# A change to a kernel

A Trainium2 kernel in raw Bass. Each change is traced through the code before it is run; then its result is given, and at the end why.

## The inputs

From the reference program:

~~~python
D_MODEL = 1024
BATCH = 1
SEQ = 1024
DEPTH = 2
N_MIXERS = 3
EPS = 1e-6
D_FF = 4 * D_MODEL
MLSTM_HEADS = 4
MLSTM_DV = D_MODEL // MLSTM_HEADS
MLSTM_DQK = MLSTM_DV // 2
MLSTM_CHUNK = 128
GATE_SOFTCAP = 15.0
MLSTM_QK = MLSTM_HEADS * MLSTM_DQK
MLSTM_IN = 2 * MLSTM_QK + 2 * D_MODEL + 2 * MLSTM_HEADS
DIFF_HEADS = 8
DIFF_DH = D_MODEL // (2 * DIFF_HEADS)
DIFF_DV = 2 * DIFF_DH
Q_BLOCK = 128
ROPE_THETA = 10000.0
SSD_INNER = 2 * D_MODEL
SSD_HEADDIM = 64
SSD_HEADS = SSD_INNER // SSD_HEADDIM
SSD_GROUPS = 8
SSD_STATE = 128
SSD_CONV = 4
SSD_CHUNK = 128
SSD_BC = SSD_GROUPS * SSD_STATE
SSD_CONV_DIM = SSD_INNER + 2 * SSD_BC
SSD_IN = SSD_INNER + SSD_CONV_DIM + SSD_HEADS
kernel_name = 'hybrid_mlstm_diffattn_ssd_trunk'
~~~

The reference program's inputs, by name, type and shape:

~~~text
x: float32 [1, 1024, 1024]
ln_mix: float32 [2, 1024]
ln_mlp: float32 [2, 1024]
w_up: float32 [2, 1024, 4096]
w_down: float32 [2, 4096, 1024]
ln_f: float32 [1024]
mlstm_w_in: float32 [1, 1024, 3080]
mlstm_b_gate: float32 [1, 8]
mlstm_norm: float32 [1, 1024]
mlstm_w_out: float32 [1, 1024, 1024]
diff_w_in: float32 [1, 1024, 3072]
diff_lam: float32 [1, 4, 64]
diff_norm: float32 [1, 128]
diff_w_out: float32 [1, 1024, 1024]
ssd_w_in: float32 [0, 1024, 6176]
ssd_conv_w: float32 [0, 4, 4096]
ssd_conv_b: float32 [0, 4096]
ssd_dt_bias: float32 [0, 32]
ssd_A_log: float32 [0, 32]
ssd_D: float32 [0, 32]
ssd_norm: float32 [0, 2048]
ssd_w_out: float32 [0, 2048, 1024]
~~~

## The kernel

This version passes the check below. Parts that the changes do not touch are left out, as marked.

~~~python
import math
import concourse.bass as bass
from concourse import mybir
from contextlib import ExitStack
import numpy as np
D = 1024
S = 1024
P = 128
NT = D // P
HALF = S // 2
NB = S // P
DFF = 4 * D
MH = 4
MV = D // MH
MQ = MV // 2
AH = 8
EPS = 1e-6
CAP = 15.0
NEG = -1e30
BATCHES = [-(-(m + 1) // 3) for m in range(NB)]
BEFORE = [sum(BATCHES[:m]) for m in range(NB)]
BATCH = sum(BATCHES)
# ... lines 23 to 30 left out
class Chain:
    def __init__(self, engine, sem):
        self.engine, self.sem, self.base, self.n = engine, sem, 0, 0
    def link(self, ins):
        ins.then_inc(self.sem, 1)
        self.n += 1
        self.engine.wait_ge(self.sem, self.base + self.n)
    def turn(self, start, index, per):
# ... lines 39 to 44 stand in the diff
    ALU, ACT, AX = mybir.AluOpType, mybir.ActivationFunctionType, mybir.AxisListType
    ds = bass.ds
    G_GATE = 0
    G_MIX = [1, 1 + 24 + 8 + 64]
    G_OUT = [g + 24 for g in G_MIX]
    G_MLP = [g + 8 for g in G_OUT]
# ... lines 51 to 53 left out
    with ExitStack() as ctx:
        def sem(name):
            return ctx.enter_context(nc.semaphore(name))
        def sb(name, shape, dt=f32, stack=ctx):
            return stack.enter_context(nc.sbuf_tensor(name, shape, dt))
        h = sb("h", [P, NT, S])
        rstd_bc = sb("rstd_bc", [P, 2, HALF])
        acc = sb("acc", [P, 2, HALF])
        relu = sb("relu", [P, 2, HALF])
        sq = sb("sq", [P, 2, HALF])
        ident = sb("ident", [P, P])
        ones = sb("ones", [P, P])
# ... lines 66 to 69 left out
        again = sb("again", [P, 2])
        gbias = sb("gbias", [36, 2])
        small = sb("small", [P, 12, NB])
        rstd = sb("rstd", [P, NB])
# ... lines 74 to 79 stand in the diff
        w_lo = sb("w_lo", [P, 2, NT, P], f32r)
        with ExitStack() as s:
            fin = sb("fin", [P, NT, S], stack=s)
            fout = sb("fout", [P, NT, D], stack=s)
        act_hi = sb("act_hi", [P, NT, S], f32r)
        act_lo = sb("act_lo", [P, NT, S], f32r)
# ... lines 86 to 112 stand in the diff
            at = sb("at", [P, NB, P], stack=s)
        hid_hi = sb("hid_hi", [P, NT, S], f32r)
# ... lines 115 to 127 stand in the diff
        aps = ctx.enter_context(nc.psum_tensor("aps", [P, 4, HALF], f32))
        mps = ctx.enter_context(nc.psum_tensor("mps", [P, 2, HALF], f32))
        const_ld, cs_ld = sem("const_ld"), sem("cs_ld")
        gate_ld = sem("gate_ld")
        x_ld = sem("x_ld")
        w_ld = [sem("w_ld0"), sem("w_ld1")]
        w_split = sem("w_split")
        const_ok = sem("const_ok")
        half_done = sem("half_done")
        evac = sem("evac")
# ... lines 138 to 145 left out
        spilled, reloaded = sem("spilled"), sem("reloaded")
        dve_chain, act_chain, pool_chain = sem("dve_chain"), sem("act_chain"), sem("pool_chain")
        lam_sums, lam_exp = sem("lam_sums"), sem("lam_exp")
        gate_act, gate_dve = sem("gate_act"), sem("gate_dve")
        gt_done, gates_ready = sem("gt_done"), sem("gates_ready")
        rowsel_ready, rb_done, nm_ready = sem("rowsel_ready"), sem("rb_done"), sem("nm_ready")
        sig_ready = sem("sig_ready")
        a_done, v_ready, e_ready, p_ready = sem("a_done"), sem("v_ready"), sem("e_ready"), sem("p_ready")
# ... lines 154 to 160 stand in the diff
        pv_done, o_out = sem("pv_done"), sem("o_out")
        oms_ready, ors_ready, on_ready = sem("oms_ready"), sem("ors_ready"), sem("on_ready")
        oy_done, oy_out = sem("oy_done"), sem("oy_out")
        ft_done, f_out, out_st = sem("ft_done"), sem("f_out"), sem("out_st")
# ... lines 165 to 275 left out
        def _(pe):
            def half_panel(g, slot, half, hi, lo, ready=None, base=0, hook=None, first=False):
# ... lines 278 to 281 left out
                for k in range(NT):
# ... lines 283 to 287 left out
                    last = nc.tensor.matmul(dps[:, half], w_hi[:, slot, k], rl, start=False,
                                            stop=(k == NT - 1))
# ... lines 290 to 295 stand in the diff
                    last = nc.tensor.matmul(mps[:, 0, j:j + 1], acc[:, j // 4, (j % 4) * P:(j % 4 + 1) * P],
                                            ones[:, 0:1], start=True, stop=True)
                last.then_inc(ss_done, 1)
# ... lines 299 to 305 left out
            def first_panel(g, e, first=False):
                half_panel(g, g % 2, 0, act_hi, act_lo, act_ready, 16 * e, first=first)
                sum_squares(e)
                half_panel(g, g % 2, 1, act_hi, act_lo, act_ready, 16 * e,
                           hook=lambda: broadcast_rstd(e), first=first)
            def panels(g, slot0, n, hi, lo, ready=None, base=0, skip=0):
                for p in range(skip, n):
                    for half in range(2):
                        half_panel(g + p, (slot0 + p) % 2, half, hi, lo,
                                   ready if p == 0 else None, base)
# ... lines 316 to 339 left out
            for d in range(NT):
# ... lines 341 to 348 left out
                last.then_inc(xt_done, 1)
            first_panel(G_GATE, 0, first=True)
            def gate_transposes():
                pe.wait_ge(gate_act, 2)
                for c in range(NB):
# ... lines 354 to 367 stand in the diff
                        c, n, b = s, 8 * hd + s, s % 2
                        tok = slice(c * P, (c + 1) * P)
# ... lines 370 to 380 stand in the diff
                        pe.wait_ge(v_ready, n + 1)
                        pe.wait_ge(st_ready, 9 * hd + c + 1)
                        if c >= 2:
                            pe.wait_ge(num_out, n - 1)
                        nc.tensor.matmul(aps[:, 2 + b, 0:MV + 1], pm[:, b], vt[:, b], start=True, stop=False)
# ... lines 386 to 391 stand in the diff
                        last = nc.tensor.transpose(aps[:, 2 * j + c // 4, (c % 4) * P:(c % 4 + 1) * P],
                                                   hn[:, c, j * P:(j + 1) * P], ident[:, :])
                last.then_inc(hy_done, 1)
# ... lines 395 to 461 stand in the diff
            for n in range(NB):
                for j in range(2):
# ... lines 464 to 470 left out
        def _(act):
# ... lines 472 to 491 left out
            def rsqrt(ready, value, ms, ln, out_, done, chain):
                act.wait_ge(ready, value)
                chain.link(nc.scalar.activation(ln, ms, ACT.Ln))
                nc.scalar.activation(out_, ln, ACT.Exp, scale=-0.5).then_inc(done, 1)
# ... lines 496 to 534 left out
            act.wait_ge(evac, 2)
            ch.link(nc.scalar.activation(g_ti, g_z[0:MH], ACT.Tanh, scale=1.0 / CAP, bias=gbias[0:MH, 1:2]))
            ch.link(nc.scalar.activation(g_tf, g_z[32:32 + MH], ACT.Tanh, scale=1.0 / CAP,
                                         bias=gbias[32:32 + MH, 1:2]))
            ch.link(nc.scalar.activation(g_ex, g_tf, ACT.Exp, scale=-CAP))
            nc.scalar.activation(g_nlf, g_ex, ACT.Ln, bias=1.0)
            nc.scalar.activation(g_li, g_ti, ACT.Copy, scale=CAP).then_inc(gate_act, 1)
# ... lines 542 to 549 stand in the diff
                g = G_MIX[0] + 6 * hd
                act.wait_ge(evac, 2 * (g + 6))
                nc.scalar.activation(mo[:, :, :], mo[:, :, :], ACT.Sigmoid).then_inc(sig_ready, 1)
                act.wait_ge(nm_ready, hd + 1)
                for s in range(NB + 1):
                    if s < NB:
                        c, n, b = s, 8 * hd + s, s % 2
                        act.wait_ge(a_done, n + 1)
                        if c >= 2:
                            act.wait_ge(n_done, n - 1)
                        nc.scalar.activation(kw[:, b], aps[:, b, 0:P], ACT.Copy, scale=cols[:, 2, c, ds(hd, 1)])
                        nc.scalar.activation(vt[:, b, 0:MV], aps[:, b, P:3 * P], ACT.Copy).then_inc(v_ready, 1)
                        if c >= 2:
                            act.wait_ge(p_ready, n - 1)
                        nc.scalar.activation(em[:, b], nm[:, c // 4, (c % 4) * P:(c % 4 + 1) * P], ACT.Exp,
                                             bias=cols[:, 0, c, ds(hd, 1)]).then_inc(e_ready, 1)
                    if s >= 1:
# ... lines 567 to 573 stand in the diff
                ch.turn(MCH, hd, 1)
                mlstm_core(hd)
# ... lines 576 to 579 left out
            act.wait_ge(half_done, 2 * G_MIX[1])
            act.dma_start(cosb[:, :], cos_t).then_inc(cs_ld, 16)
# ... lines 582 to 640 stand in the diff
            norm(4)
        @block.vector
        def _(dve):
# ... lines 644 to 649 stand in the diff
                                    AX.X, ALU.add).then_inc(lam_sums, 1)
            nc.vector.tensor_scalar(gbias[0:4, 1:2], gbias[0:4, 0:1], 1.0 / CAP, None, ALU.mult)
# ... lines 652 to 667 left out
            def newton(y, xx, out_, t):
                ch.link(nc.vector.tensor_tensor(t, y, y, ALU.mult))
                ch.link(nc.vector.tensor_tensor(t, t, xx, ALU.mult))
                ch.link(nc.vector.tensor_scalar(t, t, -0.5, 1.5, ALU.mult, ALU.add))
                return nc.vector.tensor_tensor(out_, y, t, ALU.mult)
# ... lines 673 to 682 left out
            def take(g, half, dst, scale=1.0):
                dve.wait_ge(half_done, 2 * g + half + 1)
                nc.vector.scalar_tensor_tensor(dst, dps[:, half], scale, rstd_bc[:, half], ALU.mult,
                                               ALU.mult).then_inc(evac, 1)
# ... lines 687 to 739 left out
            for d in range(NT):
                dve.wait_ge(xt_done, d + 1)
                for half in range(2):
                    nc.vector.tensor_copy(h[:, d, half * HALF:(half + 1) * HALF],
                                          aps[:, 2 * (d % 2) + half]).then_inc(xt_copied, 1)
# ... lines 745 to 747 left out
            for half in range(2):
                dve.wait_ge(half_done, half + 1)
# ... lines 750 to 755 stand in the diff
            chunk = [slice(c * P, (c + 1) * P) for c in range(NB)]
            for c in range(NB):
                last = nc.vector.tensor_tensor_scan(out=g_nb[:, chunk[c]], data0=g_nlf[:, chunk[c]],
# ... lines 759 to 763 left out
            for c in range(NB):
# ... lines 765 to 767 left out
                end = slice((c + 1) * P - 1, (c + 1) * P)
                ch.link(nc.vector.tensor_tensor(mst[:, c + 1:c + 2], g_m[:, end], g_nb[:, end], ALU.subtract))
                nc.vector.tensor_scalar(g_astate[:, chunk[c]], g_m[:, chunk[c]], mst[:, c:c + 1], None,
                                        ALU.subtract)
# ... lines 772 to 797 stand in the diff
                                            mask_sl[:, :].unsqueeze(1).broadcast_to([P, 4, P]), ALU.add)
# ... lines 799 to 804 stand in the diff
                        c, n, b = s, 8 * hd + s, s % 2
# ... lines 806 to 815 stand in the diff
                        nc.vector.scalar_tensor_tensor(st[:, 1 - b], st[:, b],
# ... lines 817 to 822 stand in the diff
                ch.link(nc.vector.tensor_tensor(small[:, 7], small[:, 7],
                                                cols[:, 1, :, ds(hd, 1)].rearrange("p a b -> p (a b)"), ALU.max))
# ... lines 825 to 827 left out
                nc.vector.tensor_scalar(small[:, 4], small[:, 9], 1.0 / MV, EPS, ALU.mult,
                                        ALU.add).then_inc(hms_ready, 1)
# ... lines 830 to 837 left out
                dve.wait_ge(spilled, 16)
                for j in range(2):
                    for half in range(2):
                        cut = slice(half * HALF, (half + 1) * HALF)
# ... lines 842 to 890 stand in the diff
                        ch.link(nc.vector.reciprocal(small[:, 0, m:m + 1], small[:, 10, m:m + 1]))
                        ch.link(nc.vector.tensor_scalar(small[:, 1, m:m + 1], small[:, 0, m:m + 1],
# ... lines 893 to 925 stand in the diff
            norm(4)
            dve.wait_ge(rstd_ready, 5)
# ... lines 928 to 947 left out
~~~

## The check

Each version is built for the chip and then run in the instruction-level simulator with its race detector on. The run must end, and the outputs must be finite and agree with the reference within bounds. A version can fail by a data race, a semaphore race, a deadlock, NaN or inf, wrong values, a read of memory that it has not written, or a refusal by the build. The simulator fills memory that was never written with NaN and refuses most reads of bytes that still belong to an earlier tile.

## Change 1, to the kernel above

~~~diff
--- before.py
+++ after.py
@@ -39,6 +39,13 @@
         self.base, self.n = start + index * per, 0
     def straight(self, start):
         self.base, self.n = start, 0
+class Feed:
+    def __init__(self, do, total):
+        self.do, self.total, self.at = do, total, 0
+    def __call__(self, n):
+        end = min(self.at + n, self.total)
+        self.do(self.at, end)
+        self.at = end
 def trunk(nc, x, ln_mix, ln_mlp, w_up, w_down, ln_f, m_w_in, m_b, m_norm, m_w_out,
           a_w_in, a_lam, a_norm, a_w_out, cos_t, sin_t, out):
     f32, f32r = mybir.dt.float32, mybir.dt.float32r
@@ -74,6 +81,7 @@
         cols = sb("cols", [P, 3, NB, MH])
         lam = sb("lam", [P, 4, 64])
         lamc = sb("lamc", [P, 4])
+        mapm = sb("mapm", [P, 2])
         mst = sb("mst", [MH, NB + 1])
         w_raw = sb("w_raw", [P, 2, NT, P])
         w_hi = sb("w_hi", [P, 2, NT, P], f32r)
@@ -86,27 +94,22 @@
         with ExitStack() as s:
             x_tok = sb("x_tok", [P, NB, D], stack=s)
         with ExitStack() as s:
-            mq = sb("mq", [P, S], stack=s)
-            mk = sb("mk", [P, S], stack=s)
-            mv = sb("mv", [P, 2, S], stack=s)
+            m_next = sb("m_next", [P, 4, S], stack=s)
+            m_cur = sb("m_cur", [P, 4, S], stack=s)
             mo = sb("mo", [P, 2, S], stack=s)
             nm = sb("nm", [P, 2, HALF], stack=s)
-            sc = sb("sc", [P, 2, HALF], stack=s)
-            rows = sb("rows", [P, S], stack=s)
-            rowsel = sb("rowsel", [P, 2, HALF], stack=s)
             vt = sb("vt", [P, 2, MV + 1], stack=s)
             st = sb("st", [P, 2, MV + 1], stack=s)
             hn = sb("hn", [P, NB, MV + 1], stack=s)
-            kw = sb("kw", [P, 2, P], stack=s)
-            em = sb("em", [P, 2, P], stack=s)
-            pm = sb("pm", [P, 2, P], stack=s)
-            qs = sb("qs", [P, 2, P], stack=s)
+            cb = sb("cb", [P, 8, P], stack=s)
         with ExitStack() as s:
-            raw = sb("raw", [P, 2, S], stack=s)
+            a_next = sb("a_next", [P, 3, S], stack=s)
             swap = sb("swap", [P, S], stack=s)
-            qr = sb("qr", [P, 2, S], stack=s)
-            kr = sb("kr", [P, 2, S], stack=s)
-            vf = sb("vf", [P, 2, S], stack=s)
+            rot = sb("rot", [P, S], stack=s)
+            q_hi = sb("q_hi", [P, 2, S], f32r, stack=s)
+            q_lo = sb("q_lo", [P, 2, S], f32r, stack=s)
+            k_hi = sb("k_hi", [P, S], f32r, stack=s)
+            k_lo = sb("k_lo", [P, S], f32r, stack=s)
             cosb = sb("cosb", [P, S], stack=s)
             sinb = sb("sinb", [P, S], stack=s)
             ee = sb("ee", [P, 2, S], stack=s)
@@ -115,13 +118,17 @@
         hid_lo = sb("hid_lo", [P, NT, S], f32r)
         def flat(t):
             return t.rearrange("p a b -> p (a b)")
+        sc, rowsel, rows = sq, relu, flat(acc[:, :, :])
+        mv_cur, mk_cur, mq_cur = m_cur[:, 0:2], m_cur[:, 2], m_cur[:, 3]
+        kw, em, pm, qs = (cb[:, 2 * j:2 * j + 2] for j in range(4))
+        selrow = flat(cb[:, :, :])
         hnf = flat(hn[:, :, :])
         g_z = flat(rowsel[:, :, :])
         g_ti, g_tf, g_ex = (flat(sc[q:q + MH]) for q in (0, 32, 64))
         g_nlf, g_afloor, g_akey, g_astate = (flat(nm[q:q + MH]) for q in (0, 32, 64, 96))
         g_li, g_nb = hnf[0:MH, 0:S], hnf[0:MH, S:2 * S]
-        g_m = flat(acc[0:MH])
-        g_out = flat(relu[:, :, :])
+        g_m = m_cur[0:MH, 0]
+        g_out = m_cur[:, 1]
         vtok = relu[:, :, :].rearrange("p a b -> p (a b)").rearrange("p (n d) -> p n d", d=P)
         o8 = sq[:, :, :].rearrange("p a b -> p (a b)").rearrange("p (n d) -> p n d", d=P)
         dps = ctx.enter_context(nc.psum_tensor("dps", [P, 2, HALF], f32))
@@ -154,7 +161,8 @@
         n_done, st_ready, num_out = sem("n_done"), sem("st_ready"), sem("num_out")
         hms_ready, hrs_ready, hy_ready = sem("hms_ready"), sem("hrs_ready"), sem("hy_ready")
         hy_done, y_out = sem("hy_done"), sem("y_out")
-        swapped, rot_ready = sem("swapped"), sem("rot_ready")
+        swapped = [sem("q_swapped"), sem("k_swapped")]
+        rot_ready, qk_hi, qk_ready = sem("rot_ready"), sem("qk_hi"), sem("qk_ready")
         vt_done, vt_ready = sem("vt_done"), sem("vt_ready")
         s_done, max_ready, exp_done = sem("s_done"), sem("max_ready"), sem("exp_done")
         comb_ready, t_done, t_out = sem("comb_ready"), sem("t_done"), sem("t_out")
@@ -290,6 +298,20 @@
                     if hook and k == 3:
                         hook()
                 last.then_inc(half_done, 1)
+            def dense(g0, slot0, start, end):
+                for u in range(start, end):
+                    p, half, k = u // 16, (u // 8) % 2, u % 8
+                    g, slot = g0 + p, (slot0 + p) % 2
+                    if k == 0:
+                        if half == 0:
+                            pe.wait_ge(w_split, g + 1)
+                        pe.wait_ge(evac, 2 * g + half - 1)
+                    rh, rl = (t[:, k, half * HALF:(half + 1) * HALF] for t in (act_hi, act_lo))
+                    nc.tensor.matmul(dps[:, half], w_hi[:, slot, k], rh, start=(k == 0), stop=False)
+                    nc.tensor.matmul(dps[:, half], w_lo[:, slot, k], rh, start=False, stop=False)
+                    last = nc.tensor.matmul(dps[:, half], w_hi[:, slot, k], rl, start=False, stop=(k == NT - 1))
+                    if k == NT - 1:
+                        last.then_inc(half_done, 1)
             def sum_squares(e):
                 pe.wait_ge(act_ready, 16 * (e + 1))
                 for j in range(NB):
@@ -354,14 +376,18 @@
                     last = nc.tensor.transpose(aps[:, c // 4, (c % 4) * P:(c % 4 + 1) * P],
                                                g_out[:, c * P:(c + 1) * P], ident[:, :])
                 last.then_inc(gt_done, 1)
-            def mlstm_core(hd):
-                pe.wait_ge(rowsel_ready, hd + 1)
+            def mlstm_core(hd, feed):
+                feed(8)
+                pe.wait_ge(rowsel_ready, 2 * hd + 1)
                 for half in range(2):
-                    nc.tensor.matmul(aps[:, half], ones[0:4, :], rowsel[0:4, half], start=True, stop=True)
+                    last = nc.tensor.matmul(aps[:, half], ones[:, :], rowsel[:, half], start=True, stop=True)
+                last.then_inc(rb_done, 1)
+                pe.wait_ge(rowsel_ready, 2 * hd + 2)
                 for half in range(2):
-                    last = nc.tensor.matmul(aps[:, 2 + half], ones[32:36, :], rowsel[32:36, half],
+                    last = nc.tensor.matmul(aps[:, 2 + half], ones[:, :], selrow[:, half * HALF:(half + 1) * HALF],
                                             start=True, stop=True)
                 last.then_inc(rb_done, 1)
+                feed(4)
                 pe.wait_ge(nm_ready, hd + 1)
                 for s in range(NB + 1):
                     if s < NB:
@@ -370,11 +396,12 @@
                         if c >= 2:
                             pe.wait_ge(p_ready, n - 1)
                             pe.wait_ge(v_ready, n - 1)
-                        nc.tensor.transpose(aps[:, b, 0:P], mk[:, tok], ident[:, :])
+                        nc.tensor.transpose(aps[:, b, 0:P], mk_cur[:, tok], ident[:, :])
                         for j in range(2):
-                            nc.tensor.transpose(aps[:, b, (1 + j) * P:(2 + j) * P], mv[:, j, tok], ident[:, :])
-                        nc.tensor.matmul(aps[:, b, 3 * P:4 * P], mk[:, tok], mq[:, tok],
+                            nc.tensor.transpose(aps[:, b, (1 + j) * P:(2 + j) * P], mv_cur[:, j, tok], ident[:, :])
+                        nc.tensor.matmul(aps[:, b, 3 * P:4 * P], mk_cur[:, tok], mq_cur[:, tok],
                                          start=True, stop=True).then_inc(a_done, 1)
+                        feed(3)
                     if s >= 1:
                         c, n, b = s - 1, 8 * hd + s - 1, (s - 1) % 2
                         pe.wait_ge(p_ready, n + 1)
@@ -386,6 +413,7 @@
                         nc.tensor.matmul(aps[:, 2 + b, 0:MV + 1], qs[:, b], st[:, b], start=False, stop=True)
                         nc.tensor.matmul(mps[:, 0, 0:MV + 1], kw[:, b], vt[:, b],
                                          start=True, stop=True).then_inc(n_done, 1)
+                        feed(2 if s < NB else 6)
                 pe.wait_ge(hy_ready, hd + 1)
                 for j in range(2):
                     for c in range(NB):
@@ -395,67 +423,77 @@
             panels(G_MIX[0], G_MIX[0] % 2, 6, act_hi, act_lo)
             gate_transposes()
             with pe.Fori(0, MH - 1) as hd:
-                mlstm_core(hd)
-                panels(G_MIX[0] + 6 * (hd + 1), G_MIX[0] % 2, 6, act_hi, act_lo)
-            mlstm_core(MH - 1)
+                feed = Feed(lambda u, v: dense(G_MIX[0] + 6 * (hd + 1), G_MIX[0] % 2, u, v), 6 * 16)
+                mlstm_core(hd, feed)
+                feed(6 * 16)
+            mlstm_core(MH - 1, lambda n: None)
             out_product(0)
             mlp(0)
-            def attention_core(i):
+            def attention_core(hd, a, feed):
+                if a:
+                    pe.wait_ge(oy_out, 2 * hd)
+                pe.wait_ge(evac, 2 * (G_MIX[1] + 3 * hd + 3))
+                for n in range(NB):
+                    last = nc.tensor.transpose(mps[:, n // 4, (n % 4) * P:(n % 4 + 1) * P],
+                                               a_next[:, 2, n * P:(n + 1) * P], ident[:, :])
+                last.then_inc(vt_done, 1)
+                feed(16)
+                pe.wait_ge(qk_ready, hd + 1)
+                for s in range(NB + 1):
+                    if s < NB:
+                        m, n = s, 8 * hd + s
+                        w = max(P * (m + 1), 2 * P)
+                        for c in range(2):
+                            if m >= 1:
+                                pe.wait_ge(exp_done, 2 * (n - 1) + c + 1)
+                            rows_ = slice(m * P, (m + 1) * P)
+                            for o in range(0, w, HALF):
+                                e = max(min(w, o + HALF), o + 2 * P)
+                                to = aps[:, 2 * c + o // HALF, 0:e - o]
+                                nc.tensor.matmul(to, q_hi[:, c, rows_], k_hi[:, o:e], start=True, stop=False)
+                                nc.tensor.matmul(to, q_lo[:, c, rows_], k_hi[:, o:e], start=False, stop=False)
+                                last = nc.tensor.matmul(to, q_hi[:, c, rows_], k_lo[:, o:e],
+                                                        start=False, stop=True)
+                            last.then_inc(s_done, 1)
+                    if s >= 1:
+                        m, n = s - 1, 8 * hd + s - 1
+                        pe.wait_ge(comb_ready, n + 1)
+                        if m == 0:
+                            pe.wait_ge(vt_ready, hd + 1)
+                        else:
+                            pe.wait_ge(o_out, n)
+                        for t in range(BATCHES[m]):
+                            u = BEFORE[m] + t
+                            if u >= 2:
+                                pe.wait_ge(t_out, BATCH * hd + u - 1)
+                            for j in range(3 * t, min(3 * t + 3, m + 1)):
+                                last = nc.tensor.transpose(mps[:, u % 2, (j % 3) * P:(j % 3 + 1) * P],
+                                                           ee[:, 0, j * P:(j + 1) * P], ident[:, :])
+                            last.then_inc(t_done, 1)
+                        feed(1 if s < NB else 4)
+                        pe.wait_ge(t_out, BATCH * hd + BEFORE[m] + BATCHES[m])
+                        for j in range(m + 1):
+                            last = nc.tensor.matmul(mps[:, 0, 3 * P:4 * P], at[:, j],
+                                                    vtok[:, j], start=(j == 0), stop=(j == m))
+                        last.then_inc(pv_done, 1)
+                        feed(2 if s < NB else 6)
+                pe.wait_ge(on_ready, hd + 1)
+                for n in range(NB):
+                    last = nc.tensor.transpose(mps[:, n // 4, (n % 4) * P:(n % 4 + 1) * P],
+                                               o8[:, n], ident[:, :])
+                last.then_inc(oy_done, 1)
+            first_panel(G_MIX[1], 2)
+            panels(G_MIX[1], G_MIX[1] % 2, 3, act_hi, act_lo, skip=1)
+            def two_heads(i, last=False):
                 for a in range(2):
-                    hd = 2 * i + a
-                    pe.wait_ge(rot_ready, 2 * hd + 2)
-                    pe.wait_ge(evac, 2 * (G_MIX[1] + 6 * i + 3 * a + 3))
-                    if a:
-                        pe.wait_ge(oy_out, 2 * hd)
-                    for n in range(NB):
-                        last = nc.tensor.transpose(mps[:, n // 4, (n % 4) * P:(n % 4 + 1) * P],
-                                                   vf[:, a, n * P:(n + 1) * P], ident[:, :])
-                    last.then_inc(vt_done, 1)
-                    for s in range(NB + 1):
-                        if s < NB:
-                            m, n = s, 8 * hd + s
-                            w = P * (m + 1)
-                            for c in range(2):
-                                if m >= 1:
-                                    pe.wait_ge(exp_done, 2 * (n - 1) + c + 1)
-                                r = slice(64 * c, 64 * c + 64)
-                                for o in range(0, w, HALF):
-                                    e = min(w, o + HALF)
-                                    last = nc.tensor.matmul(aps[:, 2 * c + o // HALF, 0:e - o],
-                                                            qr[r, a, m * P:(m + 1) * P], kr[r, a, o:e],
-                                                            start=True, stop=True)
-                                last.then_inc(s_done, 1)
-                        if s >= 1:
-                            m, n = s - 1, 8 * hd + s - 1
-                            pe.wait_ge(comb_ready, n + 1)
-                            if m == 0:
-                                pe.wait_ge(vt_ready, hd + 1)
-                            else:
-                                pe.wait_ge(o_out, n)
-                            for t in range(BATCHES[m]):
-                                u = BEFORE[m] + t
-                                if u >= 2:
-                                    pe.wait_ge(t_out, BATCH * hd + u - 1)
-                                for j in range(3 * t, min(3 * t + 3, m + 1)):
-                                    last = nc.tensor.transpose(mps[:, u % 2, (j % 3) * P:(j % 3 + 1) * P],
-                                                               ee[:, 0, j * P:(j + 1) * P], ident[:, :])
-                                last.then_inc(t_done, 1)
-                            pe.wait_ge(t_out, BATCH * hd + BEFORE[m] + BATCHES[m])
-                            for j in range(m + 1):
-                                last = nc.tensor.matmul(mps[:, 0, 3 * P:4 * P], at[:, j],
-                                                        vtok[:, j], start=(j == 0), stop=(j == m))
-                            last.then_inc(pv_done, 1)
-                    pe.wait_ge(on_ready, hd + 1)
-                    for n in range(NB):
-                        last = nc.tensor.transpose(mps[:, n // 4, (n % 4) * P:(n % 4 + 1) * P],
-                                                   o8[:, n], ident[:, :])
-                    last.then_inc(oy_done, 1)
-            first_panel(G_MIX[1], 2)
-            panels(G_MIX[1], G_MIX[1] % 2, 6, act_hi, act_lo, skip=1)
-            with pe.Fori(0, 3) as i:
-                attention_core(i)
-                panels(G_MIX[1] + 6 * (i + 1), G_MIX[1] % 2, 6, act_hi, act_lo)
-            attention_core(3)
+                    more = 0 if last and a else 3 * 16
+                    g, slot = G_MIX[1] + 6 * i + 3 * (a + 1), (G_MIX[1] + 3 * (a + 1)) % 2
+                    feed = Feed(lambda u, v: dense(g, slot, u, v), more)
+                    attention_core(2 * i + a, a, feed)
+                    feed(more)
+            with pe.Fori(0, AH // 2 - 1) as i:
+                two_heads(i)
+            two_heads(AH // 2 - 1, True)
             out_product(1)
             mlp(1)
             sum_squares(4)
@@ -542,8 +580,8 @@
             act.wait_ge(gate_dve, 1)
             nc.scalar.activation(g_out[32:32 + MH], g_afloor, ACT.Exp)
             nc.scalar.activation(g_out[64:64 + MH], g_akey, ACT.Exp)
-            nc.scalar.activation(rows[32:32 + MH, :], g_astate, ACT.Exp, scale=-1.0)
-            nc.scalar.activation(rows[0:MH, :], g_m, ACT.Copy, scale=-1.0).then_inc(gate_act, 1)
+            nc.scalar.activation(rows[32:32 + MH], g_astate, ACT.Exp, scale=-1.0)
+            nc.scalar.activation(rows[0:MH], g_m, ACT.Copy, scale=-1.0).then_inc(gate_act, 1)
             act.wait_ge(gates_ready, 1)
             MCH = ch.n
             def mlstm_core(hd):
@@ -567,7 +605,7 @@
                         c, n, b = s - 1, 8 * hd + s - 1, (s - 1) % 2
                         act.wait_ge(n_done, n + 1)
                         nc.scalar.activation(hn[:, c], aps[:, 2 + b, 0:MV + 1], ACT.Copy)
-                        nc.scalar.activation(acc[:, b, 0:MV], aps[:, 2 + b, 0:MV], ACT.Square,
+                        nc.scalar.activation(mps[:, 1, b * MV:(b + 1) * MV], aps[:, 2 + b, 0:MV], ACT.Square,
                                              accum_out=small[:, 3, c:c + 1]).then_inc(num_out, 1)
                 rsqrt(hms_ready, hd + 1, small[:, 4], small[:, 5], small[:, 6], hrs_ready, ch)
             with act.Fori(0, MH) as hd:
@@ -582,59 +620,58 @@
             act.dma_start(sinb[:, :], sin_t).then_inc(cs_ld, 16)
             norm(2)
             ACH = ch.base + ch.n
-            def attention_core(i):
-                for a in range(2):
-                    hd = 2 * i + a
-                    for j in range(2):
-                        act.wait_ge(evac, 2 * (G_MIX[1] + 6 * i + 3 * a + j + 1))
-                        if j == 1 or a == 1:
-                            act.wait_ge(rot_ready, 4 * i + 2 * a + j)
-                        for q, r in enumerate([32, 0, 96, 64]):
-                            last = nc.scalar.activation(swap[32 * q:32 * q + 32, :], raw[r:r + 32, j], ACT.Copy)
-                        last.then_inc(swapped, 1)
-                for a in range(2):
-                    hd = 2 * i + a
-                    act.wait_ge(vt_done, hd + 1)
-                    nc.scalar.activation(vtok[:, 0:4], mps[:, 0].rearrange("p (n d) -> p n d", d=P), ACT.Copy)
-                    nc.scalar.activation(vtok[:, 4:8], mps[:, 1].rearrange("p (n d) -> p n d", d=P),
-                                         ACT.Copy).then_inc(vt_ready, 1)
-                    for s in range(NB + 1):
-                        if s >= 1:
-                            m, n = s - 1, 8 * hd + s - 1
-                            for t in range(BATCHES[m]):
-                                u = BEFORE[m] + t
-                                k = min(3, m + 1 - 3 * t)
-                                act.wait_ge(t_done, BATCH * hd + u + 1)
-                                if m >= 1 and t == 0:
-                                    act.wait_ge(pv_done, n)
-                                nc.scalar.activation(at[:, 3 * t:3 * t + k],
-                                                     mps[:, u % 2, 0:k * P].rearrange("p (n d) -> p n d", d=P),
-                                                     ACT.Copy).then_inc(t_out, 1)
-                        if s < NB:
-                            m, n = s, 8 * hd + s
-                            w = P * (m + 1)
-                            for c in range(2):
-                                act.wait_ge(max_ready, 2 * n + c + 1)
-                                if m >= 1 and c == 0:
-                                    act.wait_ge(t_done, BATCH * hd + BEFORE[m])
-                                nc.scalar.activation(ee[:, c, 0:w],
-                                                     aps[:, 2 * c:2 * c + 2].rearrange("p a b -> p (a b)")[:, 0:w],
-                                                     ACT.Exp, bias=small[:, 7 + c, m:m + 1],
-                                                     accum_out=small[:, 9 + c, m:m + 1]).then_inc(exp_done, 1)
-                        if s >= 1:
-                            m, n = s - 1, 8 * hd + s - 1
-                            b = m % 2
-                            act.wait_ge(pv_done, n + 1)
-                            nc.scalar.activation(o8[:, m], mps[:, 0, 3 * P:4 * P], ACT.Copy,
-                                                 scale=small[:, 11, m:m + 1])
-                            nc.scalar.activation(acc[:, b, 0:P], mps[:, 0, 3 * P:4 * P], ACT.Square,
-                                                 scale=small[:, 11, m:m + 1],
-                                                 accum_out=small[:, 3, m:m + 1]).then_inc(o_out, 1)
-                    rsqrt(oms_ready, hd + 1, small[:, 4], small[:, 5], small[:, 6], ors_ready, ch)
-            with act.Fori(0, 4) as i:
-                ch.turn(ACH, i, 2)
-                attention_core(i)
-            ch.straight(ACH + 2 * 4)
+            def attention_core(hd):
+                for j, to in enumerate([swap[:, :], ee[:, 1]]):
+                    act.wait_ge(evac, 2 * (G_MIX[1] + 3 * hd + j + 1))
+                    for q, r in enumerate([32, 0, 96, 64]):
+                        act.dma_start(to[32 * q:32 * q + 32], a_next[r:r + 32, j]).then_inc(swapped[j], 16)
+                act.wait_ge(vt_done, hd + 1)
+                for j in range(2):
+                    last = nc.scalar.activation(vtok[:, 4 * j:4 * j + 4],
+                                                mps[:, j].rearrange("p (n d) -> p n d", d=P), ACT.Copy)
+                last.then_inc(vt_ready, 1)
+                act.wait_ge(rot_ready, 2 * hd + 1)
+                for c in range(2):
+                    last = nc.scalar.activation(q_hi[:, c], rot[:, :], ACT.Copy, scale=mapm[:, c:c + 1])
+                last.then_inc(qk_hi, 1)
+                act.wait_ge(rot_ready, 2 * hd + 2)
+                nc.scalar.activation(k_hi[:, :], ee[:, 0], ACT.Copy).then_inc(qk_hi, 1)
+                for s in range(NB + 1):
+                    if s >= 1:
+                        m, n = s - 1, 8 * hd + s - 1
+                        for t in range(BATCHES[m]):
+                            u = BEFORE[m] + t
+                            k = min(3, m + 1 - 3 * t)
+                            act.wait_ge(t_done, BATCH * hd + u + 1)
+                            if m >= 1 and t == 0:
+                                act.wait_ge(pv_done, n)
+                            nc.scalar.activation(at[:, 3 * t:3 * t + k],
+                                                 mps[:, u % 2, 0:k * P].rearrange("p (n d) -> p n d", d=P),
+                                                 ACT.Copy).then_inc(t_out, 1)
+                    if s < NB:
+                        m, n = s, 8 * hd + s
+                        w = P * (m + 1)
+                        for c in range(2):
+                            act.wait_ge(max_ready, 2 * n + c + 1)
+                            if m >= 1 and c == 0:
+                                act.wait_ge(t_done, BATCH * hd + BEFORE[m])
+                            nc.scalar.activation(ee[:, c, 0:w], flat(aps[:, 2 * c:2 * c + 2])[:, 0:w],
+                                                 ACT.Exp, bias=small[:, 7 + c, m:m + 1],
+                                                 accum_out=small[:, 9 + c, m:m + 1]).then_inc(exp_done, 1)
+                    if s >= 1:
+                        m, n = s - 1, 8 * hd + s - 1
+                        b = m % 2
+                        act.wait_ge(pv_done, n + 1)
+                        nc.scalar.activation(o8[:, m], mps[:, 0, 3 * P:4 * P], ACT.Copy,
+                                             scale=small[:, 11, m:m + 1])
+                        nc.scalar.activation(acc[:, b, 0:P], mps[:, 0, 3 * P:4 * P], ACT.Square,
+                                             scale=small[:, 11, m:m + 1],
+                                             accum_out=small[:, 3, m:m + 1]).then_inc(o_out, 1)
+                rsqrt(oms_ready, hd + 1, small[:, 4], small[:, 5], small[:, 6], ors_ready, ch)
+            with act.Fori(0, AH) as hd:
+                ch.turn(ACH, hd, 1)
+                attention_core(hd)
+            ch.straight(ACH + AH)
             split_y(1)
             emissions(3, G_OUT[1])
             mlp(1)
@@ -644,6 +681,9 @@
             dve.wait_ge(const_ld, 16 * 10)
             ch = Chain(dve, dve_chain)
             nc.vector.memset(acc[:, :, :], 0.0)
+            for c in range(2):
+                nc.vector.memset(mapm[64 * c:64 * c + 64, c:c + 1], 1.0)
+                nc.vector.memset(mapm[64 - 64 * c:128 - 64 * c, c:c + 1], 0.0)
             ch.link(nc.vector.tensor_tensor(relu[:, 0, 0:64], lam[:, 0], lam[:, 1], ALU.mult))
             ch.link(nc.vector.tensor_tensor(relu[:, 0, 64:128], lam[:, 2], lam[:, 3], ALU.mult))
             nc.vector.tensor_reduce(lamc[:, 2:4], relu[:, 0, 0:128].rearrange("p (a b) -> p a b", a=2),
@@ -750,6 +790,7 @@
                 nc.vector.tensor_tensor(g_z[0:32 + MH, half * HALF:(half + 1) * HALF], dps[0:32 + MH, half],
                                         rstd_bc[0:32 + MH, half], ALU.mult).then_inc(evac, 1)
             nc.vector.memset(g_out, 0.0)
+            nc.vector.memset(rows, 0.0)
             nc.vector.memset(vt[:, :, MV:MV + 1], 1.0)
             nc.vector.memset(mst[:, 0:1], 0.0)
             dve.wait_ge(gate_act, 1)
@@ -772,26 +813,30 @@
                 nc.vector.tensor_scalar(g_akey[:, chunk[c]], g_g[:, chunk[c]], g_m[:, end], None,
                                         ALU.subtract)
             nc.vector.tensor_tensor(g_afloor, g_nb, g_m, ALU.subtract).then_inc(gate_dve, 1)
-            def mlstm_takes(hd):
-                for p, (dst, scale) in enumerate([(mv[:, 0], 1.0), (mv[:, 1], 1.0), (mk[:, :], 1.0),
-                                                  (mq[:, :], MQ ** -0.5), (mo[:, 0], 1.0), (mo[:, 1], 1.0)]):
-                    for half in range(2):
-                        take(G_MIX[0] + 6 * hd + p, half, dst[:, half * HALF:(half + 1) * HALF], scale)
-            mlstm_takes(0)
+            def mlstm_takes(hd, start, end):
+                dsts = [(m_next[:, 0], 1.0), (m_next[:, 1], 1.0), (m_next[:, 2], 1.0),
+                        (m_next[:, 3], MQ ** -0.5), (mo[:, 0], 1.0), (mo[:, 1], 1.0)]
+                for u in range(start, end):
+                    if u % 8 == 7:
+                        (dst, scale), half = dsts[u // 16], (u // 8) % 2
+                        take(G_MIX[0] + 6 * hd + u // 16, half, dst[:, half * HALF:(half + 1) * HALF], scale)
+            mlstm_takes(0, 0, 6 * 16)
             dve.wait_ge(gt_done, 1)
             for q in range(3):
                 last = nc.vector.tensor_copy(cols[:, q], aps[:, 0:2].rearrange("p a (c r) -> p (a c) r", r=P)
                                              [:, :, 32 * q:32 * q + MH])
             ch.link(last)
             nc.vector.memset(small[:, 0, 0:1], 0.0).then_inc(gates_ready, 1)
-            def mlstm_core(hd):
-                nc.vector.tensor_scalar(rowsel[0:MH].rearrange("p a b -> p (a b)"), rows[0:MH, :],
-                                        ident[0:MH, ds(hd, 1)], None, ALU.mult)
-                nc.vector.tensor_scalar(rowsel[32:32 + MH].rearrange("p a b -> p (a b)"), rows[32:32 + MH, :],
-                                        ident[32:32 + MH, ds(hd + 32, 1)], None,
+            def mlstm_core(hd, feed):
+                dve.wait_ge(evac, 2 * (G_MIX[0] + 6 * hd + 4))
+                nc.vector.tensor_scalar(flat(rowsel[:, :, :]), rows, ident[:, ds(hd, 1)], None,
+                                        ALU.mult).then_inc(rowsel_ready, 1)
+                nc.vector.tensor_scalar(selrow, rows, ident[:, ds(hd + 32, 1)], None,
                                         ALU.mult).then_inc(rowsel_ready, 1)
                 nc.vector.memset(st[:, 0], 0.0).then_inc(st_ready, 1)
-                dve.wait_ge(rb_done, hd + 1)
+                ch.link(nc.vector.tensor_copy(m_cur[:, :, :], m_next[:, :, :]))
+                feed(8)
+                dve.wait_ge(rb_done, 2 * hd + 2)
                 for half in range(2):
                     nc.vector.tensor_tensor(nm[:, half].rearrange("p (n l) -> p n l", l=P),
                                             aps[:, half].rearrange("p (n l) -> p n l", l=P),
@@ -799,6 +844,7 @@
                 for half in range(2):
                     last = nc.vector.tensor_copy(sc[:, half], aps[:, 2 + half])
                 last.then_inc(nm_ready, 1)
+                feed(4)
                 dve.wait_ge(nm_ready, hd + 1)
                 for s in range(NB + 1):
                     if s < NB:
@@ -806,10 +852,11 @@
                         scc = sc[:, c // 4, (c % 4) * P:(c % 4 + 1) * P]
                         if c >= 2:
                             dve.wait_ge(n_done, n - 1)
-                        nc.vector.tensor_tensor(qs[:, b], mq[:, c * P:(c + 1) * P], scc, ALU.mult)
+                        nc.vector.tensor_tensor(qs[:, b], mq_cur[:, c * P:(c + 1) * P], scc, ALU.mult)
                         dve.wait_ge(e_ready, n + 1)
                         nc.vector.tensor_tensor(pm[:, b], em[:, b], aps[:, b, 3 * P:4 * P],
                                                 ALU.mult).then_inc(p_ready, 1)
+                        feed(3)
                     if s >= 1:
                         c, n, b = s - 1, 8 * hd + s - 1, (s - 1) % 2
                         dve.wait_ge(n_done, n + 1)
@@ -817,6 +864,7 @@
                                                        sc[:, c // 4, (c % 4 + 1) * P - 1:(c % 4 + 1) * P],
                                                        mps[:, 0, 0:MV + 1], ALU.mult,
                                                        ALU.add).then_inc(st_ready, 1)
+                        feed(2 if s < NB else 6)
                 dve.wait_ge(num_out, 8 * hd + 8)
                 den = hn[:, :, MV]
                 ch.link(nc.vector.scalar_tensor_tensor(small[:, 7], den, -1.0, den, ALU.mult, ALU.max))
@@ -842,49 +890,53 @@
                         nc.vector.scalar_tensor_tensor(h[:, ds(2 * hd + j, 1), cut].rearrange("p a b -> p (a b)"),
                                                        aps[:, 2 * j + half], mgain[:, ds(2 * hd + j, 1)],
                                                        mo[:, j, cut], ALU.mult, ALU.mult).then_inc(y_out, 1)
-            PER_HEAD = 10
+                dve.wait_ge(y_out, 4 * hd + 4)
+            PER_HEAD = 11
             dve.wait_ge(gate_act, 2)
             start = ch.base + ch.n
             with dve.Fori(0, MH - 1) as hd:
                 ch.turn(start, hd, PER_HEAD)
-                mlstm_core(hd)
+                feed = Feed(lambda u, v: mlstm_takes(hd + 1, u, v), 6 * 16)
+                mlstm_core(hd, feed)
                 assert ch.n == PER_HEAD
-                mlstm_takes(hd + 1)
+                feed(6 * 16)
             ch.straight(start + PER_HEAD * (MH - 1))
-            mlstm_core(MH - 1)
+            mlstm_core(MH - 1, lambda n: None)
             split_y(0)
             out_product(0)
             mlp(0)
             norm(2)
-            def attention_takes(i):
-                for a in range(2):
-                    g = G_MIX[1] + 6 * i + 3 * a
-                    for j in range(2):
-                        if a:
-                            dve.wait_ge(rot_ready, 4 * i + j + 1)
-                        for half in range(2):
-                            take(g + j, half, raw[:, j, half * HALF:(half + 1) * HALF],
-                                 (1.0 if j else 64 ** -0.5))
-                    for j, dst in enumerate([qr, kr]):
-                        dve.wait_ge(evac, 2 * (g + j + 1))
-                        nc.vector.tensor_tensor(dst[:, a], raw[:, j], cosb[:, :], ALU.mult)
-                        dve.wait_ge(swapped, 4 * i + 2 * a + j + 1)
-                        ch.link(nc.vector.tensor_tensor(swap[:, :], swap[:, :], sinb[:, :], ALU.mult))
-                        nc.vector.tensor_tensor(dst[:, a], dst[:, a], swap[:, :], ALU.add).then_inc(rot_ready, 1)
-                    for half in range(2):
-                        take(g + 2, half, vf[:, a, half * HALF:(half + 1) * HALF])
-            def attention_core(i):
-                for a in range(2):
-                    hd = 2 * i + a
-                    for m in range(NB):
-                        n = 8 * hd + m
+            def attention_takes(hd, start, end):
+                for u in range(start, end):
+                    if u % 8 == 7:
+                        j, half = u // 16, (u // 8) % 2
+                        take(G_MIX[1] + 3 * hd + j, half, a_next[:, j, half * HALF:(half + 1) * HALF],
+                             64 ** -0.5 if j == 0 else 1.0)
+            def attention_core(hd, feed):
+                dve.wait_ge(evac, 2 * (G_MIX[1] + 3 * hd + 2))
+                for j, (to, partner) in enumerate([(rot[:, :], swap[:, :]), (ee[:, 0], ee[:, 1])]):
+                    nc.vector.tensor_tensor(to, a_next[:, j], cosb[:, :], ALU.mult)
+                    dve.wait_ge(swapped[j], 64 * hd + 64)
+                    ch.link(nc.vector.tensor_tensor(partner, partner, sinb[:, :], ALU.mult))
+                    nc.vector.tensor_tensor(to, to, partner, ALU.add).then_inc(rot_ready, 1)
+                feed(8)
+                dve.wait_ge(qk_hi, 2 * hd + 1)
+                for c in range(2):
+                    nc.vector.scalar_tensor_tensor(q_lo[:, c], rot[:, :], mapm[:, c:c + 1],
+                                                   q_hi[:, c].bitcast(f32), ALU.mult, ALU.subtract)
+                dve.wait_ge(qk_hi, 2 * hd + 2)
+                nc.vector.tensor_tensor(k_lo[:, :], ee[:, 0], k_hi[:, :].bitcast(f32),
+                                        ALU.subtract).then_inc(qk_ready, 1)
+                feed(8)
+                for s in range(NB + 1):
+                    if s < NB:
+                        m, n = s, 8 * hd + s
                         w = P * (m + 1)
                         for c in range(2):
                             dve.wait_ge(s_done, 2 * n + c + 1)
                             diag = aps[:, 2 * c + m // 4, (m % 4) * P:(m % 4 + 1) * P]
                             ch.link(nc.vector.tensor_tensor(diag, diag, mask_qk[:, :], ALU.add))
-                            nc.vector.tensor_reduce(small[:, 7 + c, m:m + 1],
-                                                    aps[:, 2 * c:2 * c + 2].rearrange("p a b -> p (a b)")[:, 0:w],
+                            nc.vector.tensor_reduce(small[:, 7 + c, m:m + 1], flat(aps[:, 2 * c:2 * c + 2])[:, 0:w],
                                                     AX.X, ALU.max, negate=True).then_inc(max_ready, 1)
                         dve.wait_ge(exp_done, 2 * n + 2)
                         nc.vector.reciprocal(small[:, 11, m:m + 1], small[:, 9, m:m + 1])
@@ -893,33 +945,32 @@
                                                         small[:, 9, m:m + 1], lamc[:, 0:1], ALU.mult, ALU.mult))
                         nc.vector.scalar_tensor_tensor(ee[:, 0, 0:w], ee[:, 1, 0:w], small[:, 1, m:m + 1],
                                                        ee[:, 0, 0:w], ALU.mult, ALU.add).then_inc(comb_ready, 1)
-                    dve.wait_ge(o_out, 8 * hd + 8)
-                    nc.vector.tensor_scalar(small[:, 4], small[:, 3], 1.0 / (D // AH), EPS, ALU.mult,
-                                            ALU.add).then_inc(oms_ready, 1)
-                    dve.wait_ge(ors_ready, hd + 1)
-                    ch.link(newton(small[:, 6], small[:, 4], small[:, 2], small[:, 5]))
-                    nc.vector.tensor_tensor(o8, o8, small[:, 2].unsqueeze(2).broadcast_to([P, NB, P]),
-                                            ALU.mult).then_inc(on_ready, 1)
-                    dve.wait_ge(oy_done, hd + 1)
-                    dve.wait_ge(spilled, 32)
-                    for half in range(2):
-                        nc.vector.tensor_scalar(h[:, ds(hd, 1), half * HALF:(half + 1) * HALF]
-                                                .rearrange("p a b -> p (a b)"), mps[:, half], again[:, 1:2],
-                                                None, ALU.mult).then_inc(oy_out, 1)
+                    if s >= 1:
+                        feed(3 if s < NB else 10)
+                dve.wait_ge(o_out, 8 * hd + 8)
+                nc.vector.tensor_scalar(small[:, 4], small[:, 3], 1.0 / (D // AH), EPS, ALU.mult,
+                                        ALU.add).then_inc(oms_ready, 1)
+                dve.wait_ge(ors_ready, hd + 1)
+                ch.link(newton(small[:, 6], small[:, 4], small[:, 2], small[:, 5]))
+                nc.vector.tensor_tensor(o8, o8, small[:, 2].unsqueeze(2).broadcast_to([P, NB, P]),
+                                        ALU.mult).then_inc(on_ready, 1)
+                dve.wait_ge(oy_done, hd + 1)
+                dve.wait_ge(spilled, 32)
+                for half in range(2):
+                    nc.vector.tensor_scalar(flat(h[:, ds(hd, 1), half * HALF:(half + 1) * HALF]),
+                                            mps[:, half], again[:, 1:2], None, ALU.mult).then_inc(oy_out, 1)
             dve.wait_ge(cs_ld, 32)
-            PER_TAKE, PER_CORE = 4, 2 * (4 * NB + 4)
+            attention_takes(0, 0, 3 * 16)
+            PER_HEAD = 2 + 4 * NB + 4
             start = ch.base + ch.n
-            ch.straight(start)
-            attention_takes(0)
-            assert ch.n == PER_TAKE
-            start += PER_TAKE
-            with dve.Fori(0, AH // 2 - 1) as i:
-                ch.turn(start, i, PER_TAKE + PER_CORE)
-                attention_core(i)
-                attention_takes(i + 1)
-                assert ch.n == PER_TAKE + PER_CORE
-            ch.straight(start + (PER_TAKE + PER_CORE) * (AH // 2 - 1))
-            attention_core(AH // 2 - 1)
+            with dve.Fori(0, AH - 1) as hd:
+                ch.turn(start, hd, PER_HEAD)
+                feed = Feed(lambda u, v: attention_takes(hd + 1, u, v), 3 * 16)
+                attention_core(hd, feed)
+                assert ch.n == PER_HEAD
+                feed(3 * 16)
+            ch.straight(start + PER_HEAD * (AH - 1))
+            attention_core(AH - 1, lambda n: None)
             split_y(1)
             out_product(1)
             mlp(1)
~~~

### Trace

1. The diff in order.
 - `Feed` slices work units, clipped to a total.
 - `mapm` [P,2] is new.
 - The mLSTM overlay gets `m_next`, `m_cur` and `cb`; the attention overlay gets `a_next`, `rot`, `q_hi/q_lo/k_hi/k_lo`.
 - Aliases: `sc` is sq, `rowsel` is relu, `rows` is acc, `selrow` is cb; `g_m` and `g_out` move into m_cur.
 - `swapped` becomes two semaphores; `qk_hi` and `qk_ready` are new.
 - PE: `dense` projects the next head in slices; `rb_done` and `rowsel_ready` count two per head; scores use hi/lo float32r.
 - ACT: junk squares go to mps bank 1; the swap becomes four DMAs; q and k are rounded.
 - DVE: sliced takes, a copy into m_cur, a y_out wait, chain counts 11 and 2+4*NB+4.

2. Space. mLSTM overlay in bytes: 16384+16384+8192+4096+2056+2056+8224+4096 = 61488. Attention: 12+4+4+8+8+4+4+4+4+8+4 KiB = 65536. Both are freed before hid_hi and hid_lo, which take 65536 at that place. The overlay therefore does not raise the peak; only mapm adds 8 bytes. The visible persistent buffers plus hid come to about 203 KiB of the roughly 208 usable, and the unseen ones look like a few masks and gains. No overflow is shown.

3. Does anything unwritten enter the full-height `ones[:, :]` matmul? `memset(rows, 0.0)` fills acc before gate_dve; ACT then writes rows 0:4 and 32:36 and raises gate_act to 2, which DVE awaits. Multiplying by ident column hd or hd+32 leaves one row and zeros. PE's sum_squares read of acc precedes the second gate half, which DVE awaited before the memset. ACT's old squares into acc would have destroyed rows, but they now go to mps bank 1. PE and DVE use bank 0 there, so no bank is shared.

4. Aliases of cb. `selrow` is rewritten for hd+1 after DVE passed n_done 8hd+8, so PE has finished kw, pm and qs. ACT's first kw and em writes follow nm_ready, and DVE raises that after rb_done 2hd+2, hence after PE read selrow. DVE's own qs and pm follow the same wait. Closed.

5. m_next and m_cur. For hd=0 the wait is evac >= 2*(1+4)=10, and gate plus six panels give 14. The copy is linked before `feed(8)`, so the take at u=7 cannot overtake it. PE reads m_cur after nm_ready; the previous head's reads ended by n_done. g_m was read before gate_act 2 and g_out before gt_done; both come before the first copy. x_tok lies under these buffers, but DVE waited on xt_done for all eight d.

6. Is mo overwritten while the head still needs it? DVE units inside the core: 8+4+8*3+7*2+6=56. mo's first take is u=71, in the final `feed(6*16)`, after the y_out products. The m_next takes up to u=55 hit a buffer already copied. Closed by arithmetic.

7. mLSTM deadlock. `dense` at block b needs the take of block b-2, that is DVE at position 8b-8 or more. PE's blocks 0 and 1 need only the earlier head's takes. PE positions: 8, 12, 15 (s=0), 18 and 20 (s=1), 48 and 50 (s=7), then 56; DVE has the same list. At s=1 PE starts u=16 and needs the take at 7, already made by DVE after its copy. DVE's take at 15 needs PE through 15, fed in s=1 right after a_done, before PE waits on p_ready. At s=7 PE starts u=48, needing take 39; DVE reaches it at s=5. The final 56..95 run in parallel on both. No cycle.

8. mLSTM PSUM. The broadcasts rewrite aps 0..3 for hd+1; PE first waits rowsel_ready 2hd+3, issued after `dve.wait_ge(y_out, 4 * hd + 4)`. ACT's reads ended by num_out. The open dps group is alone in its bank while other matmuls interleave, so `first_mm` clearing one bank (the Trainium skill's PSUM page) cannot reach it.

9. Chain counts. The mLSTM core gains one link, 10 to 11. Attention: two rotation links, four per m (one per map, then reciprocal and product), four at the end: 38 = 2+32+4. Takes have none. ACT has one rsqrt per head, eight in all.

10. Swap DMAs. ACT waits evac for both halves of panel j, then issues four copies of +16; DVE waits 64*hd+64, the full count. The DMA page says only the full count means landed, and this meets it. The next head's DMAs come after ACT passed rot_ready and oms_ready, so swap and ee[:,1] are free. Takes into a_next[:,0:2] follow both swapped waits. Panel 2's first take (u=39) follows qk_hi, which ACT raises after vt_done.

11. Rounded operands. q_hi is rot times mapm, which is 1/0 and 0/1 on the two halves by four memsets starting at partition 0 or 64. q_lo reads rot after qk_hi 2hd+1; k_lo reads ee[:,0] after 2hd+2; qk_ready follows both on DVE, and ACT's writes are covered through qk_hi. Overwriting ee[:,0] by the first Exp waits on max_ready, later in DVE order. PE's old reads of q and k precede vt_done and oy_done, which ACT and DVE await. Score widths: m=0 uses 256; m=4 has o=512, e=768; m=7 ends at 1024. Extra columns are written from valid k and not read.

12. Can a=0 overwrite mps while DVE still reads the previous head's output? It has no oy_out wait. DVE units in the core: 8+8+7*3+10=47, so the take at u=47 falls in the last `feed(3 * 16)`, after the oy products. PE waits for evac 2*(97+3hd+3), which includes it. Closed, by one unit.

13. Attention deadlock. PE goes to 16, then 17 and 19 at s=1, up to 37, 41, 47; DVE goes 8, 16, 19 at s=1, up to 37, 47. PE's u=16 needs the take at 7, which DVE makes after rotation without needing scores. At s, DVE's three units follow comb m=s, whose scores PE issued before that step's feeds; PE's feeds need only DVE at u-8. At s=8 DVE feeds without another wait. PE feeds seven heads (six in the loop, then a=0), and DVE loops seven times.

14. Slots: 100+6i is even and 103+6i odd, matching `slot`. The code splitting weights is left out; only its w_split count is used.

15. The riskiest access is the vt transposes into mps at a=0, closed by the 48th unit's take behind the oy products. No fault was found; the forecast is a pass, with residual doubt on unseen users of sq, relu and acc.

Verdict before the run: it passes the check (chance of passing: 82 in 100).

### Result

The version passed the check.

## Why change 1 passed

A near version failed with a semaphore race:

~~~text
SemaphoreRace: DVE (I-7977) waits for semaphore $149 swapped >= 64, which can be met by Activation (I-6410) (incremented it to 16), Activation (I-6411) (incremented it to 32), Activation (I-6412) (incremented it to 48), Activation (I-6413) (incremented it to 64) and also by Activation (I-6419) (incremented it to 80), Activation (I-6420) (incremented it to 96), Activation (I-6421) (incremented it to 112), Activation (I-6422) (incremented it to 128): on hardware the wait may pass after either.
~~~

From that version to this one:

~~~diff
--- before.py
+++ after.py
@@ -162,5 +162,6 @@
         hms_ready, hrs_ready, hy_ready = sem("hms_ready"), sem("hrs_ready"), sem("hy_ready")
         hy_done, y_out = sem("hy_done"), sem("y_out")
-        swapped, rot_ready, qk_hi, qk_ready = sem("swapped"), sem("rot_ready"), sem("qk_hi"), sem("qk_ready")
+        swapped = [sem("q_swapped"), sem("k_swapped")]
+        rot_ready, qk_hi, qk_ready = sem("rot_ready"), sem("qk_hi"), sem("qk_ready")
         vt_done, vt_ready = sem("vt_done"), sem("vt_ready")
         s_done, max_ready, exp_done = sem("s_done"), sem("max_ready"), sem("exp_done")
@@ -624,5 +625,5 @@
                     act.wait_ge(evac, 2 * (G_MIX[1] + 3 * hd + j + 1))
                     for q, r in enumerate([32, 0, 96, 64]):
-                        act.dma_start(to[32 * q:32 * q + 32], a_next[r:r + 32, j]).then_inc(swapped, 16)
+                        act.dma_start(to[32 * q:32 * q + 32], a_next[r:r + 32, j]).then_inc(swapped[j], 16)
                 act.wait_ge(vt_done, hd + 1)
                 for j in range(2):
@@ -916,5 +917,5 @@
                 for j, (to, partner) in enumerate([(rot[:, :], swap[:, :]), (ee[:, 0], ee[:, 1])]):
                     nc.vector.tensor_tensor(to, a_next[:, j], cosb[:, :], ALU.mult)
-                    dve.wait_ge(swapped, 128 * hd + 64 * (j + 1))
+                    dve.wait_ge(swapped[j], 64 * hd + 64)
                     ch.link(nc.vector.tensor_tensor(partner, partner, sinb[:, :], ALU.mult))
                     nc.vector.tensor_tensor(to, to, partner, ALU.add).then_inc(rot_ready, 1)
~~~

The easiest place to break is the partner swap. Activation queues four DMAs from `a_next[:, 0]`, then, gated only by `evac`, four from `a_next[:, 1]`. Nothing makes the k copies wait for the q copies to land.

The near version put all eight on one `swapped`, with `dve.wait_ge(swapped, 128 * hd + 64 * (j + 1))`. For hd=0 the q wait is 64. The message names I-6410 to I-6413, which reach 64, and I-6419 to I-6422, which take the same semaphore to 128: either group can meet it. DVE could then multiply `swap` by `sinb` before q's halves had moved.

The message states the rule, and the Trainium skill's DMA page agrees: two DMAs in flight on one semaphore can fill each other's count.

Here `.then_inc(swapped[j], 16)` and `dve.wait_ge(swapped[j], 64 * hd + 64)` give each panel its own count. Four copies add 64 per head, so only all four meet the wait. Head hd+1 cannot add early: Activation first passes `act.wait_ge(rot_ready, 2 * hd + 1)` and `2 * hd + 2`, which DVE raises after its two swapped waits.

On a chip. No chip run of this version is shown, and a pass in the simulator leaves that open.

The trace in hindsight. The forecast was right. Step 10 is the deciding one: it finds four copies of 16 per panel, the wait `64*hd+64`, and the next head's DMAs behind rot_ready. It leaves one thing unsaid: a full count alone is not enough, since the near version also waited for totals of 64 and 128. The separate semaphore per panel is what keeps k's increments out of q's wait. Step 15 named the vt transposes as riskiest instead; that closing recounts correctly, 8+8+21+10=47 units before the oy products and take u=47 after. Steps 2, 14 and 15 touch left-out lines (other buffers, the weight split, other users of sq, relu and acc); the pass settles that the buffers of step 2 fit, and the other two for the simulator only.

To carry over. When copies by an engine become DMAs, check that every increment of a wait's semaphore that the wait does not count is ordered after the wait or after the increments that it counts; two groups in flight together and awaited separately need separate semaphores even if each wait names a full total.
